# A change to a kernel

A Trainium2 kernel in raw Bass. Each change is traced through the code before it is run; then its result is given, and at the end why.

## The inputs

From the reference program:

~~~python
D_MODEL = 1024
BATCH = 1
SEQ = 512
DEPTH = 2
HEAD_DIM = 64
D_CONV = 512
D_LRU = 512
N_CONV_GROUPS = D_CONV // HEAD_DIM
N_LRU_HEADS = D_LRU // HEAD_DIM
D_MIX = D_CONV + D_LRU
D_IN = 3 * D_CONV + 2 * D_LRU
CONV_A_WIDTH = 3
CONV_B_WIDTH = 4
LRU_C = 8.0
D_FF = 3072
N_EXPERTS = 8
TOP_K = 2
D_FF_EXPERT = 3584
MOE_BLOCK = 128
N_DENSE = (DEPTH + 1) // 2
N_MOE = DEPTH // 2
EPS = 1e-6
kernel_name = "hymba_conv_rglru_moe_trunk"
_drawn_inputs = setup_inputs
def setup_inputs(seed: int = 0) -> dict:
    key = jax.random.key(seed)
    ks = jax.random.split(key, 24)
    f32 = jnp.float32
    def nrm(k, shape, fan_in):
        return jax.random.normal(k, shape, f32) * (fan_in ** -0.5)
    def gain(k, shape):
        return 1.0 + 0.05 * jax.random.normal(k, shape, f32)
    def small(k, shape):
        return 0.02 * jax.random.normal(k, shape, f32)
    u = jax.random.uniform(ks[10], (DEPTH, D_LRU), f32, 0.9, 0.999)
    s_root = u ** (1.0 / LRU_C)
    lam = jnp.log(s_root) - jnp.log1p(-s_root)
    return {
        "x": jax.random.normal(ks[0], (BATCH, SEQ, D_MODEL), f32),
        "norm_mix_g": gain(ks[1], (DEPTH, D_MODEL)),
        "w_in": nrm(ks[2], (DEPTH, D_MODEL, D_IN), D_MODEL),
        "conv_a_w": nrm(ks[3], (DEPTH, CONV_A_WIDTH, D_CONV), CONV_A_WIDTH),
        "conv_a_b": small(ks[4], (DEPTH, D_CONV)),
        "conv_b_w": nrm(ks[5], (DEPTH, CONV_B_WIDTH, D_LRU), CONV_B_WIDTH),
        "conv_b_b": small(ks[6], (DEPTH, D_LRU)),
        "lru_w_r": nrm(ks[7], (DEPTH, N_LRU_HEADS, HEAD_DIM, HEAD_DIM), HEAD_DIM),
        "lru_b_r": small(ks[8], (DEPTH, D_LRU)),
        "lru_w_i": nrm(ks[9], (DEPTH, N_LRU_HEADS, HEAD_DIM, HEAD_DIM), HEAD_DIM),
        "lru_b_i": small(ks[11], (DEPTH, D_LRU)),
        "lru_lambda": lam,
        "mix_out_g": gain(ks[12], (DEPTH, D_MIX)),
        "w_out": nrm(ks[13], (DEPTH, D_MIX, D_MODEL), D_MIX),
        "norm_ffn_g": gain(ks[14], (DEPTH, D_MODEL)),
        "ffn_w1": nrm(ks[15], (N_DENSE, D_MODEL, D_FF), D_MODEL),
        "ffn_w3": nrm(ks[16], (N_DENSE, D_MODEL, D_FF), D_MODEL),
        "ffn_w2": nrm(ks[17], (N_DENSE, D_FF, D_MODEL), D_FF),
        "router_w": nrm(ks[18], (N_MOE, D_MODEL, N_EXPERTS), D_MODEL),
        "expert_w1": nrm(ks[19], (N_MOE, N_EXPERTS, D_MODEL, D_FF_EXPERT), D_MODEL),
        "expert_w3": nrm(ks[20], (N_MOE, N_EXPERTS, D_MODEL, D_FF_EXPERT), D_MODEL),
        "expert_w2": nrm(ks[21], (N_MOE, N_EXPERTS, D_FF_EXPERT, D_MODEL), D_FF_EXPERT),
        "final_g": gain(ks[22], (D_MODEL,)),
    }
def setup_inputs(seed=0):
    import zlib
    import numpy as np
    out = dict(_drawn_inputs(seed))
    spreads = {}
    factors = {'lru_b_r': 4.31, 'lru_b_i': 5.647}
    for name, (base, spread) in spreads.items():
        noise = np.random.default_rng([zlib.crc32(name.encode()), seed]).standard_normal(out[name].shape)
        drawn = base * np.exp(spread * noise) if base else spread * noise
        out[name] = __import__('jax').numpy.asarray(drawn.astype(out[name].dtype))
    for name, factor in factors.items():
        out[name] = (out[name] * factor).astype(out[name].dtype)
    return out
~~~

## The kernel

This version passes the check below. Parts that the changes do not touch are left out, as marked.

~~~python
from contextlib import ExitStack
import concourse.bass as bass
from concourse import mybir
P = 128
F32 = mybir.dt.float32
F32R = mybir.dt.float32r
U32 = mybir.dt.uint32
I32 = mybir.dt.int32
ALU = mybir.AluOpType
ACT = mybir.ActivationFunctionType
AX = mybir.AxisListType.X
D = 1024
T = 512
KD = D // P
TB = T // P
# ... lines 16 to 18 left out
E = 8
# ... lines 20 to 22 left out
MIX_UNITS = 14
# ... lines 24 to 27 left out
WIN = 192
# ... lines 29 to 32 left out
LEAD = 5
MORE = (2 * T - 1) // WIN
DEEP = (T - 1) // WIN
VIS = E + MORE + 1
F0 = 2
FFN_BASE = MIX_UNITS
MIX1_BASE = FFN_BASE + 2 * 3 * FFN_G
MOE_BASE = MIX1_BASE + MIX_UNITS
# ... lines 41 to 46 left out
def build_program(nc, x, norm_mix_g, w_in, conv_a_w, conv_a_b, conv_b_w, conv_b_b, lru_w_r, lru_b_r,
                  lru_w_i, lru_b_i, lru_lambda, mix_out_g, w_out, norm_ffn_g, ffn_w1, ffn_w3, ffn_w2,
                  router_w, expert_w1, expert_w3, expert_w2, final_g, out):
    with ExitStack() as ctx:
# ... lines 51 to 57 left out
        XN = sb("XN", [P, 2, KD, T], F32R)
        RES = sb("RES", [P, TB, D], F32)
        OV = sb("OV", [P, 8192], F32)
        hid = sb("hid", [P, 2, 2 * HALF], F32R)
        ident = sb("ident", [P, P], F32)
# ... lines 63 to 67 left out
        RW = sb("RW", [P, KD, 2 * E], F32R)
# ... lines 69 to 71 left out
        addr = sb("addr", [P, 2, TB], U32)
        tok = sb("tok", [P, TB], U32)
        lists = sb("lists", [P, 2, VIS], U32)
        idx = sb("idx", [P, 2], U32)
        sizes = sb("sizes", [1, E], I32)
        table = sb("table", [1, 8], I32)
        PS = ctx.enter_context(nc.psum_tensor("PS", [P, 8, 512], F32))
        mhalf, eps1, tiny, warm = (small[:, i:i + 1] for i in range(4))
        Y = OV[:, 0:4096].rearrange("p (t n) -> p t n", t=KD)
        xc = OV[:, 4096:5120].rearrange("p (c n) -> p c n", c=2)
        sq = OV[:, 5632:6656].rearrange("p (c n) -> p c n", c=2)
        tT, tq, tS, tu = (OV[:, 5120 + 512 * i:5632 + 512 * i] for i in range(4))
        BD = OV[:, 7168:8192].rearrange("p (g j n) -> p g j n", g=2, j=JT)
        xt = OV[:, 0:2048].rearrange("p (b n) -> p b n", b=2)
        junk = OV[:, 2048:4096].rearrange("p (b n) -> p b n", b=2)
        gB = OV[:, 4096:5120]
        prow = OV[:, 5120:5248]
        XF = XN.rearrange("p a k n -> p (a k n)")
# ... lines 90 to 92 left out
        c1, s1, sl, c3, hm = (OV[:, 512 * i:512 * i + 512].rearrange("p (b n) -> p b n", b=2) for i in range(5))
        gath = OV[:, 2560:4608].rearrange("p (b n) -> p b n", b=2)
        yt = OV[:, 4608:6656].rearrange("p (b n) -> p b n", b=2)
        c1c = OV[:, 0:2048].rearrange("p (b n) -> p b n", b=2)
        sA, hM, sE, hE, tE = (OV[:, GROUP * i:GROUP * i + GROUP] for i in range(5))
        gF = OV[:, 7168:8192]
        rt = [OV[:, 6656 + 32 * i:6688 + 32 * i] for i in range(16)]
        r3 = [v.rearrange("p (b e) -> p b e", b=TB) for v in rt]
        eio = r3[15]
        vec = rt[14]
        m1, i1, m2, i2, gd, zero8 = (vec[:, a:b] for a, b in ((0, 4), (4, 8), (8, 12), (12, 16), (16, 20), (24, 32)))
        extra, cum, cumx, cbase = (rt[12][:, 8 * i:8 * i + 8] for i in range(4))
# ... lines 105 to 110 stand in the diff
        x_tok = nc.dram_tensor("x_tok", [T, D], F32)
        y_rows = nc.dram_tensor("y_rows", [VIS * WIN, D], F32)
        l_rows = nc.dram_tensor("l_rows", [WIN * VIS, 1], U32)
        names = """x0 x1 x2 x3 raw00 raw01 raw10 raw11 raw20 raw21 prm_in bd_in gB0_in gB_in gF_in rw_in
          const_ok bd_zero step prm_T prm_ok lam_exp sp_ok rw_hi rw_ok warm_up
          ss_done mean_done rs_done xt_done xT_done xhi_done xlo_done x_stored
          hi_done lo_done z_done xc_ready gr_used gc_used xa_used gate_done tr_done ti_done T_done S_done
          yout_done sq_done stat_done rt_done yn_done yhi_done ylo_done wout_done res_done
# ... lines 119 to 125 stand in the diff
            return v.rearrange("(k p) n -> p k n", p=P)
        win_v = [lanes(w_in[l]) for l in range(LAYERS)]
        wout_v = [lanes(w_out[l]) for l in range(LAYERS)]
# ... lines 129 to 133 left out
        done_at = {t: i for i, t in enumerate(Y_TILES[0] + Y_TILES[1])}
        def half(h):
            return slice(h * UNIT // 2, (h + 1) * UNIT // 2)
# ... lines 137 to 148 left out
        def first_windows(eng, visit):
            eng.wait_ge(s["sizes_ok"], 1)
            with eng.Fori(0, E) as v:
                c = eng.value_load(sizes[0:1, bass.ds(v, 1)], min_val=0, max_val=1)
# ... lines 153 to 156 left out
        def further_windows(eng, visit, *args):
            eng.wait_ge(s["table_ok"], 1)
            n_more = eng.value_load(table[0:1, 7:8], min_val=0, max_val=MORE)
            with eng.Fori(0, MORE) as j:
                with eng.If(j < n_more):
                    visit(j + E, *args)
# ... lines 163 to 166 left out
        def _(sp):
# ... lines 168 to 212 left out
            sp.wait_ge(s["table_ok"], 1)
# ... lines 214 to 229 left out
        def _(act):
# ... lines 231 to 245 left out
            def split(u0, du, q, halves=(0, 1)):
                r = u0 % RAW
                for h in halves:
                    act.wait_ge(s[f"raw{r}{h}"], q * 16 + 16 * (u0 // RAW + 1))
                    act.activation(whi[:, u0 % CONV, half(h)], raw[:, r, half(h)],
                                   ACT.Copy).then_inc(s["hi_done"], 1)
# ... lines 252 to 259 left out
            def x_hi(n):
# ... lines 261 to 263 left out
                act.activation(XN[:, 0, :, b * P:(b + 1) * P], src, ACT.Copy).then_inc(s["xhi_done"], 1)
# ... lines 265 to 298 left out
            def y_hi(l, t):
                act.wait_ge(s["yn_done"], 8 * l + done_at[t] + 1)
                act.activation(XN[:, 0, t, :], Y[:, t, :], ACT.Copy).then_inc(s["yhi_done"], 1)
            def mixer(l):
                for jj in range(2):
# ... lines 304 to 316 left out
                    act.activation(Y[:, 2 * jj:2 * jj + 2, :], PS[:, b:b + 2, :],
                                   ACT.Copy).then_inc(s["gc_used"], 1)
# ... lines 319 to 336 left out
            def hidden(u0, du, q, f0, df, n):
# ... lines 338 to 341 left out
                for i in range(4):
                    b, f = i % 2, f0 + i
                    act.wait_ge(s["w1_done"], df + (f + 1))
                    act.activation(c1[:, b, 0:n], PS[:, b, n:2 * n], ACT.Copy).then_inc(s["c1_done"], 1)
# ... lines 346 to 349 left out
                    act.activation(c3[:, b, 0:n], PS[:, 2 + b, n:2 * n], ACT.Copy).then_inc(s["c3_done"], 1)
# ... lines 351 to 353 left out
                    act.activation(hid[:, b, 0:n], hm[:, b, 0:n], ACT.Copy).then_inc(s["hh_done"], 1)
                    ahead(i, 2)
            def x_split(i):
                act.wait_ge(s["gT_done"], i * 2 + 1)
                for b in range(2):
                    act.activation(XH[:, 4 * b:4 * b + 4, :], PS[:, b, :].rearrange("p (k n) -> p k n", n=P),
                                   ACT.Copy).then_inc(s["ghi_done"], 1)
            def x_split_ext(i):
                act.wait_ge(s["gT_done"], i * 2 + 2)
                act.activation(XE[:, :, 0:EXT], e_T[:, :, 0:EXT], ACT.Copy).then_inc(s["ghi_done"], 1)
# ... lines 364 to 368 left out
            def silu(i, g, n, ext):
# ... lines 370 to 372 left out
                if ext:
                    act.activation(tE[0:EXT], PS[EXT:2 * EXT, 1, :], ACT.Copy).then_inc(s["e_up"], 1)
# ... lines 375 to 379 left out
            def gate_ext(i, g, n):
                act.wait_ge(s["unit_used"], i * UNITS + g * 6 + (CONV + n))
                act.activation(tE[0:EXT], PS[EXT:2 * EXT, 3, :], ACT.Copy).then_inc(s["e_gate"], 1)
# ... lines 383 to 388 left out
            def visit(i, ext):
# ... lines 390 to 417 left out
                if ext:
                    act.activation(yt[0:EXT, 1, :].rearrange("p (a n) -> p a n", a=2), PS[EXT:2 * EXT, 6:8, :],
                                   ACT.Copy).then_inc(s["y_part"], 1)
                else:
                    act.sem_inc(s["y_part"], 1)
                act.activation(yt[:, 0, :].rearrange("p (a n) -> p a n", a=2), PS[:, 4:6, :],
                               ACT.Copy).then_inc(s["y_evac"], 1)
                x_split_ext(i + 1)
                m_split(i, g, 9, 10)
            for l in range(LAYERS):
                if l:
                    act.wait_ge(s["zero_out"], 1)
# ... lines 430 to 432 left out
                if l == 0:
                    act.wait_ge(s["rw_in"], 16)
                    act.activation(RW[:, :, 0:E], praw, ACT.Copy).then_inc(s["rw_hi"], 1)
# ... lines 436 to 438 left out
                mixer(l)
                nxt = (FFN_BASE, MOE_BASE)[l]
                for i in range(2):
# ... lines 442 to 447 stand in the diff
                    act.activation(warm, mhalf, ACT.Silu).then_inc(s["warm_up"], 1)
# ... lines 449 to 457 stand in the diff
            act.activation(warm, mhalf, ACT.Silu).then_inc(s["warm_up"], 1)
            x_split(0)
# ... lines 460 to 466 left out
        def _(dve):
# ... lines 468 to 472 left out
            def step(ins):
                steps[0] += 1
                ins.then_inc(s["step"], 1)
                dve.wait_ge(s["step"], steps[0])
            def split(u0, du, halves=(0, 1)):
                w = u0 % CONV
                for h in halves:
                    dve.wait_ge(s["hi_done"], du * 2 + (2 * u0 + h + 1))
                    dve.tensor_tensor(wlo[:, w, half(h)], raw[:, u0 % RAW, half(h)], whi[:, w, half(h)].bitcast(F32),
                                      ALU.subtract).then_inc(s["lo_done"], 1)
            def mix_split(l, i):
                mix_gate(dve, l, i)
                split(base_of[l] + i, 0)
            def mean(n):
                dve.wait_ge(s["ss_done"], n + 1)
                dve.tensor_scalar(SM[:, 20 + n:21 + n], SM[:, n:n + 1], 1.0 / D, EPS, ALU.mult,
                                  ALU.add).then_inc(s["mean_done"], 1)
            def x_lo(n):
# ... lines 491 to 493 left out
                cols = slice(b * P, (b + 1) * P)
                dve.tensor_tensor(XN[:, 1, :, cols], src, XN[:, 0, :, cols].bitcast(F32),
                                  ALU.subtract).then_inc(s["xlo_done"], 1)
            def norm(q, add):
                for b in range(TB):
# ... lines 499 to 504 left out
                    if b >= 2:
                        dve.wait_ge(s["xT_done"], n - 1)
                        if q == 3:
                            dve.wait_ge(s["x_stored"], 16 * (b - 1))
                    dve.wait_ge(s["rs_done"], n + 1)
                    dve.scalar_tensor_tensor(xt[:, b % 2, :], RES[:, b, :], SM[:, 40 + n:41 + n], gB, ALU.mult,
                                             ALU.mult).then_inc(s["xt_done"], 1)
# ... lines 512 to 527 left out
            def lru(l, jj, c):
# ... lines 529 to 540 left out
                dve.tensor_tensor(Y[:, t, :], tS, Y[:, t, :], ALU.mult).then_inc(s["yout_done"], 1)
            def pair_norm(l, p):
                dve.wait_ge(s["rt_done"], 4 * l + p + 1)
                step(dve.reciprocal(PS[:, 6:8, :], PS[:, 6:8, :]))
                for c in range(2):
                    t = Y_TILES[p // 2][2 * (p % 2) + c]
                    g = C_MG + 8 * l + t
                    dve.scalar_tensor_tensor(Y[:, t, :], Y[:, t, :], prm[:, g:g + 1], PS[:, 6 + c, :], ALU.mult,
                                             ALU.mult).then_inc(s["yn_done"], 1)
# ... lines 550 to 553 left out
            def mixer(l):
                for jj in range(2):
# ... lines 556 to 585 left out
                    dve.tensor_tensor(Y[:, 2 * jj:2 * jj + 2, :], Y[:, 2 * jj:2 * jj + 2, :], PS[:, b:b + 2, :],
                                      ALU.mult).then_inc(s["yout_done"], 2)
# ... lines 588 to 598 left out
            def add_mixer(l):
                def add(b):
                    dve.wait_ge(s["wout_done"], TB * l + b + 1)
                    p = 2 * (b % 2)
                    dve.tensor_tensor(RES[:, b, :].rearrange("p (a n) -> p a n", a=2),
                                      RES[:, b, :].rearrange("p (a n) -> p a n", a=2), PS[:, p:p + 2, :],
                                      ALU.add).then_inc(s["res_done"], 1)
                return add
            def hidden(u0, du, f0, df, n):
# ... lines 608 to 611 left out
                for i in range(4):
# ... lines 613 to 622 left out
                    dve.tensor_tensor(hm[:, b, 0:n], hm[:, b, 0:n], sl[:, b, 0:n],
                                      ALU.mult).then_inc(s["hm_done"], 1)
# ... lines 625 to 702 left out
            def constants():
                dve.wait_ge(s["rw_hi"], 1)
                dve.tensor_tensor(RW[:, :, E:2 * E], praw, RW[:, :, 0:E].bitcast(F32),
                                  ALU.subtract).then_inc(s["rw_ok"], 1)
                step(dve.tensor_scalar(prm2[:, 0:16], prm[:, C_BR:C_BR + 16], 0.5, None, ALU.mult))
                step(dve.tensor_scalar(lamw[:, 16:24], lam, -2.0, 0.0, ALU.mult, ALU.max))
# ... lines 709 to 712 left out
                step(dve.tensor_tensor(sx, ye, r, ALU.mult))
                step(dve.tensor_tensor(s2, sx, sx, ALU.mult))
                step(dve.tensor_scalar(pl, s2, 1.0 / 17, None, ALU.mult))
                for k in range(15, 1, -2):
                    step(dve.scalar_tensor_tensor(pl, pl, 1.0 / k, s2, ALU.add, ALU.mult))
                step(dve.scalar_tensor_tensor(pl, pl, 1.0, sx, ALU.add, ALU.mult))
                dve.scalar_tensor_tensor(prm2[:, C_SP2:C_SP2 + 8], pl, 4.0, lamw[:, 16:24], ALU.mult,
# ... lines 720 to 723 left out
            dve.scalar_tensor_tensor(lamw[:, 0:8], lam, -1.0, lam, ALU.mult, ALU.max).then_inc(s["prm_ok"], 1)
            for l in range(LAYERS):
# ... lines 726 to 729 left out
                    constants()
                mixer(l)
                nxt = (FFN_BASE, MOE_BASE)[l]
# ... lines 733 to 741 stand in the diff
                        dve.wait_ge(s["w2_done"], F0 + (h + 1) * 2 * FFN_G)
                        for c in range(2):
                            r = RES[:, 2 * h + c, :].rearrange("p (a n) -> p a n", a=2)
                            dve.tensor_tensor(r, r, PS[:, 4 + 2 * c:6 + 2 * c, :],
                                              ALU.add).then_inc(s["y_evac"], 1)
            def each(v):
# ... lines 748 to 757 stand in the diff
                step(dve.scalar_tensor_tensor(eq, eio, -float(E), eq, ALU.add, ALU.mult))
                step(dve.tensor_reduce(i, eq, AX, ALU.min))
                step(dve.scalar_tensor_tensor(mask, eio, -float(E), each(i), ALU.add, ALU.is_equal))
            pick(L, m1, i1, k1)
            step(dve.tensor_scalar(L2, k1, -2.0, 1.0, ALU.mult, ALU.add))
            step(dve.scalar_tensor_tensor(L2, L2, BIG, L, ALU.mult, ALU.min))
            pick(L2, m2, i2, k2)
            sel0 = pre[:, 0:E]
            pre3 = pre.rearrange("p (b e) -> p b e", e=E)
            step(dve.tensor_tensor(r3[10], k1, k2, ALU.add))
            step(dve.memset(sel0, 0.0))
            for b in range(TB):
                ins = dve.tensor_tensor(pre3[:, b + 1, :], pre3[:, b, :], r3[10][:, b, :], ALU.add)
                if b < TB - 1:
                    step(ins)
            ins.then_inc(s["sel_ok"], 1)
            dve.wait_ge(s["sel_ok"], 1)
            dve.tensor_tensor(gd, m2, m1, ALU.subtract).then_inc(s["gd_ok"], 1)
            step(dve.memset(zero8, 0.0))
            step(dve.memset(yt[0:WIN - P, 1, :], 0.0))
            dve.wait_ge(s["pos_done"], 1)
            step(dve.tensor_copy(pos, PS[:, 1, 0:40]))
# ... lines 780 to 788 stand in the diff
            step(dve.tensor_tensor_scan(cum, extra, zero8, 0.0, ALU.add, ALU.add))
            step(dve.tensor_tensor(cumx, cum, extra, ALU.subtract))
            step(dve.tensor_scalar(cumx, cumx, float(E - 1), None, ALU.add))
            step(dve.tensor_tensor(cbase, cumx, r3[15][:, 0, :], ALU.subtract))
            w1m = eq
            step(dve.tensor_scalar(w1m, rank, float(WIN), None, ALU.is_ge))
            step(dve.tensor_copy(wn, w1m))
            for d in range(2, DEEP + 1):
                step(dve.scalar_tensor_tensor(wn, rank, float(WIN * d), wn, ALU.is_ge, ALU.add))
            step(dve.tensor_tensor(ad, wn, every(cbase), ALU.add))
            step(dve.tensor_tensor(ad, ad, w1m, ALU.mult))
            step(dve.tensor_tensor(ad, ad, eio, ALU.add))
            step(dve.scalar_tensor_tensor(wn, wn, -float(WIN), rank, ALU.mult, ALU.add))
            step(dve.scalar_tensor_tensor(ad, wn, float(VIS), ad, ALU.mult, ALU.add))
            for n, k in enumerate((k1, k2)):
                step(dve.tensor_tensor(eq, ad, k, ALU.mult))
                step(dve.tensor_reduce((i1, i2)[n], eq, AX, ALU.add))
                ins = dve.tensor_copy(addr[:, n, :], (i1, i2)[n])
                if n == 0:
                    step(ins)
            ins.then_inc(s["addr_ok"], 1)
            step(dve.memset(m1, 0.0))
            ev = rt[0]
            for j in range(MORE + 1):
                step(dve.tensor_scalar(eq[:, 0, :], cum, float(j), None, ALU.is_le))
                step(dve.tensor_reduce(ev[:, j:j + 1], eq[:, 0, :], AX, ALU.add))
            step(dve.tensor_scalar(ev[:, 0:MORE + 1], ev[:, 0:MORE + 1], float(E - 1), None, ALU.min))
            step(dve.tensor_copy(ev[:, 7:8], cum[:, E - 1:E]))
            if MORE + 1 < 7:
                step(dve.memset(ev[:, MORE + 1:7], 0.0))
            dve.tensor_copy(table[:, :], ev[0:1, 0:8]).then_inc(s["table_ok"], 1)
            dve.wait_ge(s["gate_exp"], 1)
# ... lines 821 to 828 stand in the diff
            dve.wait_ge(s["lo_done"], n_more * (2 * UNITS) + 2 * (MOE_BASE + E * UNITS + LEAD))
            dve.sem_inc(s["stream_end"], 1)
            dve.wait_ge(s["gF_in"], 16)
            for b in range(TB + 1):
                if b < TB:
                    g1, g2 = (raw[:, b % RAW, D * i:D * i + D] for i in range(2))
                    dve.wait_ge(s[f"fin{b}"], 32)
                    step(dve.scalar_tensor_tensor(RES[:, b, :], g1, gates[:, 0, b:b + 1], RES[:, b, :], ALU.mult,
                                                  ALU.add))
                    dve.scalar_tensor_tensor(RES[:, b, :], g2, gates[:, 1, b:b + 1], RES[:, b, :], ALU.mult,
                                             ALU.add).then_inc(s["fin_acc"], 1)
                    mean(4 * TB + b)
                if b:
                    n = 4 * TB + b - 1
                    dve.wait_ge(s["rs_done"], n + 1)
                    dve.scalar_tensor_tensor(RES[:, b - 1, :], RES[:, b - 1, :], SM[:, 40 + n:41 + n], gF, ALU.mult,
                                             ALU.mult).then_inc(s["fin_ready"], 1)
        @block.gpsimd
        def _(pool):
# ... lines 848 to 852 left out
            def gate_weights(l):
                for n, w in enumerate((lru_w_r, lru_w_i)):
# ... lines 855 to 861 left out
            made(pool.memset(ident[:, :], 0.0))
# ... lines 863 to 869 left out
            made(pool.memset(lists[:, :, :], 0))
            made(pool.iota(tok[:, :], pattern=[[P, TB]], base=0, channel_multiplier=1))
            pool.wait_ge(s["bd_zero"], k[0])
            made(pool.affine_select(out=ident[:, :], in_=ident[:, :], compare_op=ALU.not_equal, fill=1.0, base=0,
                                    pattern=[[-1, P]], channel_multiplier=1))
            made(pool.affine_select(out=tri[:, :], in_=tri[:, :], compare_op=ALU.is_gt, fill=0.0, base=0,
                                    pattern=[[1, P]], channel_multiplier=-1))
# ... lines 877 to 881 left out
            pool.sem_inc(s["const_ok"], 1)
# ... lines 883 to 890 left out
            pool.memset(gath[:, 0, :], 0.0).then_inc(s["list_zero"], 1)
            pool.wait_ge(s["list_zero"], 1)
            y_v = y_rows[:, :].rearrange("(s v) n -> s v n", v=VIS)
            l_v = l_rows[:, :].rearrange("(s v) one -> s (v one)", v=VIS)
            blocks = ((0, P), (P, WIN))
            zeros = gath[:, 0:1, :].broadcast_to([P, VIS - E, D])
            pool.dma_start(y_v[0:P, E:VIS, :], zeros).then_inc(s["y_stored"], 16)
            pool.dma_start(y_v[P:WIN, E:VIS, :], zeros[0:WIN - P]).then_inc(s["list_out"], 16)
            for a, b in blocks:
                pool.dma_start(l_v[a:b, :], gath[0:b - a, 0, 0:VIS].bitcast(U32)).then_inc(s["list_out"], 16)
# ... lines 901 to 905 left out
            pool.wait_ge(s["list_out"], 48)
            pool.sem_inc(s["zero_out"], 1)
# ... lines 908 to 910 left out
            pool.dma_start(gF, final_g.partition_broadcast(P)).then_inc(s["gF_in"], 16)
            pool.wait_ge(s["yout_done"], 14)
            gain(3, norm_ffn_g[1])
# ... lines 914 to 919 stand in the diff
                if b:
                    if b >= 2:
# ... lines 922 to 946 stand in the diff
                                            bass.IndirectOffsetOnAxis(idx[0:b - a, n:n + 1], 0)
                                            ).then_inc(s["gath_in"], 16)
            def visit(i):
                gather(i + 1)
                held(s["y_evac"], i * 2 + 6)
                for n, (a, b) in enumerate(blocks):
                    pool.dma_start(y_v[a:b, bass.ds(i, 1), :].rearrange("s v n -> s (v n)"),
# ... lines 954 to 960 stand in the diff
            pool.wait_ge(s["stream_end"], 1)
            for b in range(TB):
                if b >= RAW:
                    pool.wait_ge(s["fin_acc"], b - RAW + 1)
                for n in range(2):
                    pool.indirect_dma_start(raw[:, b % RAW, D * n:D * n + D], None, y_rows[:, :],
                                            bass.IndirectOffsetOnAxis(addr[:, n, b:b + 1], 0)
# ... lines 968 to 971 left out
        def _(pe):
# ... lines 973 to 975 left out
            def mm(out_, lhsT, rhs, start, stop):
                return pe.matmul(out_, lhsT, rhs, start=start, stop=stop, skip_group_check=True)
            def x_T(q, b):
                n = q * TB + b
                if b >= 2:
                    pe.wait_ge(s["xlo_done"], n - 1)
# ... lines 982 to 990 left out
                for k in range(KD):
                    ins = pe.transpose(PS[:, 4 + 2 * (b % 2) + k // 4, (k % 4) * P:(k % 4 + 1) * P],
                                       xt[:, b % 2, k * P:(k + 1) * P], ident[:, :])
                ins.then_inc(s["xT_done"], 1)
            def z_tile(l, i, c):
                w = (base_of[l] + i) % CONV
                o = PS[:, bank(i) + c, :]
                for k in range(KD):
                    a = slice(k * 256 + c * P, k * 256 + c * P + P)
                    mm(o, whi[:, w, a], XN[:, 0, k, :], k == 0, False)
                    mm(o, whi[:, w, a], XN[:, 1, k, :], False, False)
                    ins = mm(o, wlo[:, w, a], XN[:, 0, k, :], False, k == KD - 1)
# ... lines 1003 to 1015 left out
            def gate_mm(l, jj, c):
# ... lines 1017 to 1023 left out
                mm(PS[:, 4, :], BD[:, 0, j, :], xc[:, c, :], True, True)
                mm(PS[:, 5, :], BD[:, 1, j, :], xc[:, c, :], True, True).then_inc(s["gate_done"], 1)
            def stat(l, p):
                pe.wait_ge(s["sq_done"], 4 * l + p + 1)
                if p:
                    pe.wait_ge(s["yn_done"], 8 * l + 2 * p)
# ... lines 1030 to 1035 stand in the diff
                pe.wait_ge(s["xlo_done"], 8 * l + 4)
                for i in range(10):
                    z_waits(l, i)
# ... lines 1039 to 1048 left out
                for b, places in ((0, range(6)), (1, range(6)), (0, (6, 7)), (1, (6, 7)), (2, range(8)), (3, range(8))):
                    if places[0] == 0:
# ... lines 1051 to 1054 left out
                        else:
                            pe.wait_ge(s["res_done"], 4 * l + b - 1)
                    cols = slice(b * P, b * P + P)
                    for pos in places:
                        t = OUT_TILES[pos]
                        if b == 0:
                            if pos == 2:
                                stat(l, 3)
                            pe.wait_ge(s["ylo_done"], 8 * l + pos + 1)
                            pe.wait_ge(s["lo_done"], 2 * (base_of[l] + 10 + pos // 2 + 1))
                        w = (base_of[l] + 10 + pos // 2) % CONV
                        for xs, ws in ((0, whi), (0, wlo), (1, whi)):
                            for h in range(2):
                                a = (pos % 2) * D + h * 512
                                ins = mm(PS[:, 2 * (b % 2) + h, :], XN[:, xs, t, cols], ws[:, w, a:a + 512],
                                         pos == 0 and xs == 0 and ws is whi, pos == 7 and xs == 1)
                    if places[-1] == 7:
                        ins.then_inc(s["wout_done"], 1)
# ... lines 1073 to 1079 stand in the diff
                    u = u0 + 3 * (t // 2) + part
                    if b == 0:
                        pe.wait_ge(s["lo_done"], du * 2 + 2 * (u + 1))
# ... lines 1083 to 1085 left out
                    for k in range(KD):
                        a = slice(k * 256 + b * P, k * 256 + b * P + P)
                        mm(PS[:, bk, 0:2 * n], whi[:, w, a], XN[:, :, k, xo:xo + n], k == 0, False)
                        ins = mm(PS[:, bk, 0:n], wlo[:, w, a], XN[:, 0, k, xo:xo + n], False, k == KD - 1)
                    ins.then_inc(s[done], 1)
            def down(u0, du, f0, df, t, blocks, first, last):
# ... lines 1092 to 1097 left out
                for n, (lo, hi) in enumerate(blocks):
                    for xs, ws in ((0, whi), (0, wlo), (1, whi)):
                        for h in range(2):
                            a = b * D + h * 512
                            ins = mm(PS[:, 4 + 2 * n + h, :], hid[:, b, xs * HALF + lo:xs * HALF + hi], ws[:, w, a:a + 512],
                                     first and xs == 0 and ws is whi, last and xs == 1)
                ins.then_inc(s["w2_done"], 1)
            def channel_mixer(u0, du, f0, df, tiles, n, xo, free, between=None, early=None):
                blocks = ((0, P), (P, n)) if n > P else ((0, P),)
# ... lines 1107 to 1110 left out
                if early:
                    pe.wait_ge(s["xlo_done"], 8)
                if free is not None:
                    pe.wait_ge(s["y_evac"], free)
                down(u0, du, f0, df, 0, blocks, True, False)
                loops = (tiles - 4) // 4
                with pe.Fori(0, loops) as it:
                    for d in range(2, 6):
                        up(u0, it * 6 + du, f0, it * 4 + df, d, n, xo)
                        down(u0, it * 6 + du, f0, it * 4 + df, d - 1, blocks, False, False)
                for t in range(4 * loops + 2, tiles):
                    up(u0, du, f0, df, t, n, xo)
                    down(u0, du, f0, df, t - 1, blocks, False, False)
                if between:
                    between()
                down(u0, du, f0, df, tiles - 1, blocks, False, True)
            def gT(i):
                pe.wait_ge(s["gath_in"], i * 32 + 32)
                pe.wait_ge(s["a_free"], i * GROUPS + 1)
                for k in range(KD):
                    ins = pe.transpose(PS[:, k // 4, (k % 4) * P:(k % 4 + 1) * P], gath[:, 0, k * P:(k + 1) * P],
                                       ident[:, :])
# ... lines 1133 to 1159 left out
            def m_down(i, g, n0, first, last, ext):
                for q in range(2):
                    u = MOE_BASE + n0 + q
                    w = u % CONV
                    for j in range(2):
                        pe.wait_ge(s["lo_done"], i * (2 * UNITS) + g * 12 + (2 * u + j + 1))
                        t = 2 * q + j
                        ts = slice(t * P, (t + 1) * P)
                        opens, closes = first and t == 0, last and t == 3
                        for hs, ws in ((hidH, whi), (hidH, wlo), (hidL, whi)):
                            for h in range(2):
                                a = j * D + h * GROUP
                                ins = mm(PS[:, 4 + h, :], hs[:, ts], ws[:, w, a:a + GROUP],
                                         opens and hs is hidH and ws is whi, closes and hs is hidL)
                        if ext:
                            for ws in (whi, wlo):
                                for h in range(2):
                                    a = j * D + h * GROUP
                                    ins = mm(PS[:, 6 + h, :], hidE[:, ts], ws[:, w, a:a + GROUP],
                                             opens and ws is whi, closes and ws is wlo)
                    ins.then_inc(s["unit_used"], 1)
            def m_T(i, g, ext):
                pe.wait_ge(s["h_done"], i * GROUPS + g + 2)
                for t in range(4):
                    ins = pe.transpose(PS[:, 2, t * P:(t + 1) * P], hM[:, t * P:(t + 1) * P], ident[:, :])
                if ext:
                    for t in range(4):
                        ins = pe.transpose(PS[:, 3, t * P:(t + 1) * P], hE[:, t * P:(t + 1) * P], ident[:, :])
                ins.then_inc(s["T_ready"], 1)
            def m_group(i, g, ext, first):
# ... lines 1190 to 1193 left out
                if first:
                    pe.wait_ge(s["y_evac"], i * 2 + 4)
                m_down(i, g, 2, first, False, ext)
# ... lines 1197 to 1211 left out
            pe.wait_ge(s["const_ok"], 1)
            pe.transpose(PS[:, 4, 0:C_END], prow[0:C_END, :], ident[0:C_END, 0:C_END]).then_inc(s["prm_T"], 1)
            mixer(0)
            pe.wait_ge(s["xlo_done"], 6)
            pe.wait_ge(s["res_done"], 4)
            for h in range(2):
# ... lines 1218 to 1236 stand in the diff
            further_windows(pe, visit, True)
_INS = ["x", "norm_mix_g", "w_in", "conv_a_w", "conv_a_b", "conv_b_w", "conv_b_b", "lru_w_r", "lru_b_r",
        "lru_w_i", "lru_b_i", "lru_lambda", "mix_out_g", "w_out", "norm_ffn_g", "ffn_w1", "ffn_w3", "ffn_w2",
# ... lines 1240 to 1254 left out
~~~

## The check

Each version is built for the chip and then run in the instruction-level simulator with its race detector on. The run must end, and the outputs must be finite and agree with the reference within bounds. A version can fail by a data race, a semaphore race, a deadlock, NaN or inf, wrong values, a read of memory that it has not written, or a refusal by the build. The simulator fills memory that was never written with NaN and refuses most reads of bytes that still belong to an earlier tile.

## Change 1, to the kernel above

~~~diff
--- before.py
+++ after.py
@@ -105,6 +105,9 @@
         pre = OV[:, 6848:6888]
         pos = OV[:, 6912:6952]
         lamw = OV[:, 6656:6784]
+        LT = OV[:, 5632:6144]
+        S0 = OV[:, 4608:5376].rearrange("p (b n) -> p b n", b=TB)
+        slots, tokf = OV[:, 5376:5376 + WIN], OV[:, 5568:5568 + TB]
         praw = OV[:, 5248:5312].rearrange("p (k e) -> p k e", k=KD)
         e_T = PS[:, 2:4, :].rearrange("p a (k n) -> p (a k) n", n=P)
         h_T = PS[:, 3, :].rearrange("p (t n) -> p t n", n=P)
@@ -119,7 +122,7 @@
           w1_done w3_done w2_done c1_done s1_done sl_done c3_done s3_done hm_done hh_done hl_done
           unit_used a_free h_done T_ready hid_hi hid_ok e_up e_sum e_gate e_lin
           y_part y_evac gath_in gT_done ghi_done glo_done y_stored
-          log_done log_sb gd_ok gate_exp sel_ok pos_done addr_ok list_zero zero_out list_out lists_in idx_ok turns sizes_ok table_ok
+          log_done log_sb log_T first_sel first_list gd_ok gate_exp sel_ok pos_done addr_ok list_zero zero_out list_out lists_in idx_ok turns sizes_ok table_ok
           stream_end fin0 fin1 fin2 fin3 fin_acc fin_ready out_done""".split()
         s = {n: sem(n) for n in names}
         def lanes(v):
@@ -442,6 +445,10 @@
                     split(nxt + i, 0, 0)
                 norm(2 * l + 1, lambda b: (s["res_done"], l * TB + b + 1))
                 act.wait_ge(s["wout_done"], TB * (l + 1))
+                if l:
+                    for a, b in ((0, TB - 1), (TB - 1, TB)):
+                        act.wait_ge(s["log_done"], b)
+                        act.activation(LT[0:E, a * P:b * P], PS[0:E, a // 3, a * P:b * P], ACT.Copy).then_inc(s["log_sb"], 1)
                 for i in range(2, 3 if l == 0 else LEAD):
                     split(nxt + i, 0, 0)
                 if l == 0:
@@ -449,9 +456,6 @@
                     for h in range(2):
                         with act.Fori(0, FFN_G // 2) as g:
                             hidden(FFN_BASE + 3 + h * 3 * FFN_G, g * 6, g * 2, F0 + h * 2 * FFN_G, g * 4, HALF)
-            act.wait_ge(s["log_done"], 1)
-            act.activation(r3[0], PS[:, 0, 0:64].rearrange("p (b e) -> p b e", b=TB)[:, :, E:2 * E],
-                           ACT.Copy).then_inc(s["log_sb"], 1)
             act.wait_ge(s["gd_ok"], 1)
             act.activation(gates[:, 1, :], gd, ACT.Exp).then_inc(s["gate_exp"], 1)
             act.wait_ge(s["warm_up"], 1)
@@ -733,9 +737,8 @@
                 for i in range(2):
                     split(nxt + i, 0)
                 norm(2 * l + 1, add_mixer(l))
-                for i in range(2, 3 if l == 0 else LEAD):
-                    split(nxt + i, 0)
                 if l == 0:
+                    split(nxt + 2, 0)
                     for h in range(2):
                         with dve.Fori(0, FFN_G // 2) as g:
                             hidden(FFN_BASE + 3 + h * 3 * FFN_G, g * 6, F0 + h * 2 * FFN_G, g * 4, HALF)
@@ -748,10 +751,10 @@
                 return v.unsqueeze(2).broadcast_to([P, TB, E])
             def every(v):
                 return v.unsqueeze(1).broadcast_to([P, TB, E])
-            L, eq, k1, L2, k2 = r3[1], r3[2], r3[3], r3[4], r3[5]
-            dve.wait_ge(s["log_sb"], 1)
-            dve.wait_ge(s["const_ok"], 2)
-            step(dve.tensor_tensor(L, PS[:, 0, 0:64].rearrange("p (b e) -> p b e", b=TB)[:, :, 0:E], r3[0], ALU.add))
+            L = PS[:, 2, 0:TB * E].rearrange("p (b e) -> p b e", b=TB)
+            eq, k1, L2, k2 = r3[2], r3[3], r3[4], r3[5]
+            dve.wait_ge(s["log_T"], 1)
+            dve.wait_ge(s["const_ok"], 4)
             def pick(v, m, i, mask):
                 step(dve.tensor_reduce(m, v, AX, ALU.max))
                 step(dve.tensor_tensor(eq, v, each(m), ALU.is_equal))
@@ -780,9 +783,16 @@
             rank = pos[:, 0:32].rearrange("p (b e) -> p b e", b=TB)
             count = pos[:, 32:40]
             wn, ad = r3[11], r3[13]
+            for b in range(TB):
+                ins = dve.tensor_scalar(S0[:, b, :], slots, pos[:, E * b:E * b + 1], r3[10][:, b, 0:1],
+                                        ALU.is_equal, ALU.mult)
+            ins.then_inc(s["first_sel"], 1)
             step(dve.tensor_scalar(cum, count, float(P), None, ALU.is_gt))
             dve.tensor_copy(sizes[:, :], cum[0:1, :]).then_inc(s["sizes_ok"], 1)
             dve.wait_ge(s["sizes_ok"], 1)
+            dve.wait_ge(s["first_list"], 1)
+            dve.tensor_copy(idx[:, 0:1], PS[:, 3, 0:1])
+            dve.tensor_copy(idx[0:WIN - P, 1:2], PS[0:WIN - P, 3, 1:2]).then_inc(s["idx_ok"], 1)
             step(dve.tensor_scalar(extra, count, float(WIN), None, ALU.is_gt))
             for d in range(2, DEEP + 1):
                 step(dve.scalar_tensor_tensor(extra, count, float(WIN * d), extra, ALU.is_gt, ALU.add))
@@ -821,8 +831,11 @@
             step(dve.tensor_scalar(gates[:, 0, :], gates[:, 1, :], 1.0, None, ALU.add))
             step(dve.reciprocal(gates[:, 0, :], gates[:, 0, :]))
             step(dve.tensor_tensor(gates[:, 1, :], gates[:, 1, :], gates[:, 0, :], ALU.mult))
+            split(MOE_BASE + 2, 0)
             x_split(0)
             x_split_ext(0)
+            for i in range(3, LEAD):
+                split(MOE_BASE + i, 0)
             first_windows(dve, visit)
             further_windows(dve, visit, True)
             n_more = dve.value_load(table[0:1, 7:8], min_val=0, max_val=MORE)
@@ -914,6 +927,10 @@
             pool.wait_ge(s["yout_done"], 16)
             pool.iota(eio, pattern=[[0, TB], [1, E]], base=0, channel_multiplier=0,
                       allow_small_or_imprecise_dtypes=True).then_inc(s["const_ok"], 1)
+            pool.iota(slots, pattern=[[1, WIN]], base=0, channel_multiplier=0,
+                      allow_small_or_imprecise_dtypes=True).then_inc(s["const_ok"], 1)
+            pool.iota(tokf, pattern=[[P, TB]], base=0, channel_multiplier=1,
+                      allow_small_or_imprecise_dtypes=True).then_inc(s["const_ok"], 1)
             for b in range(TB + 1):
                 if b < TB:
                     rsqrt(3 * TB + b)
@@ -922,25 +939,14 @@
                         pool.wait_ge(s["x_stored"], 16 * (b - 1))
                     pool.wait_ge(s["xt_done"], 3 * TB + b)
                     pool.dma_start(x_tok[(b - 1) * P:b * P, :], xt[:, (b - 1) % 2, :]).then_inc(s["x_stored"], 16)
-            pool.wait_ge(s["addr_ok"], 1)
-            for n in range(2):
-                for b in range(TB):
-                    pool.indirect_dma_start(l_rows[:, :], bass.IndirectOffsetOnAxis(addr[:, n, b:b + 1], 0),
-                                            tok[:, b:b + 1], None).then_inc(s["list_out"], 16)
-            pool.wait_ge(s["list_out"], 48 + 16 * 2 * TB)
-            for n, (a, b) in enumerate(blocks):
-                pool.dma_start(lists[0:b - a, n, :], l_v[a:b, :]).then_inc(s["lists_in"], 16)
-            pool.wait_ge(s["lists_in"], 32)
-            pool.wait_ge(s["x_stored"], 16 * TB)
             def held(semaphore, value):
                 pool.wait_ge(semaphore, value)
                 pool.sem_inc(s["turns"], 1)
             def gather(v, first=False):
                 if not first:
                     held(s["gT_done"], v * 2)
-                pool.tensor_copy(idx[:, :], lists[:, :, 0] if first else
-                                 lists[:, :, bass.ds(v, 1)].rearrange("p b one -> p (b one)")
-                                 ).then_inc(s["idx_ok"], 1)
+                    pool.tensor_copy(idx[:, :], lists[:, :, bass.ds(v, 1)].rearrange("p b one -> p (b one)")
+                                     ).then_inc(s["idx_ok"], 1)
                 held(s["idx_ok"], 1 if first else v + 1)
                 for n, (a, b) in enumerate(blocks):
                     pool.indirect_dma_start(gath[0:b - a, n, :], None, x_tok[:, :],
@@ -954,7 +960,17 @@
                                    yt[0:b - a, n, :]).then_inc(s["y_stored"], 16)
                 held(s["y_stored"], i * 32 + 48)
                 held(s["gath_in"], i * 32 + 64)
+            pool.wait_ge(s["x_stored"], 16 * TB)
             gather(0, first=True)
+            pool.wait_ge(s["addr_ok"], 1)
+            for n in range(2):
+                for b in range(TB):
+                    pool.indirect_dma_start(l_rows[:, :], bass.IndirectOffsetOnAxis(addr[:, n, b:b + 1], 0),
+                                            tok[:, b:b + 1], None).then_inc(s["list_out"], 16)
+            pool.wait_ge(s["list_out"], 48 + 16 * 2 * TB)
+            for n, (a, b) in enumerate(blocks):
+                pool.dma_start(lists[0:b - a, n, :], l_v[a:b, :]).then_inc(s["lists_in"], 16)
+            pool.wait_ge(s["lists_in"], 32)
             with pool.Fori(0, E) as v:
                 visit(v)
             further_windows(pool, visit)
@@ -1030,6 +1046,14 @@
                 for c in range(2):
                     ins = mm(PS[:, 6 + c, :], groups[:, :], sq[:, c, :], True, True)
                 ins.then_inc(s["stat_done"], 1)
+            def router(b):
+                pe.wait_ge(s["xlo_done"], 3 * TB + b + 1)
+                cols = slice(b * P, b * P + P)
+                for k in range(KD):
+                    mm(PS[0:E, b // 3, cols], RW[:, k, 0:E], XN[:, 0, k, cols], k == 0, False)
+                    mm(PS[0:E, b // 3, cols], RW[:, k, E:2 * E], XN[:, 0, k, cols], False, False)
+                    ins = mm(PS[0:E, b // 3, cols], RW[:, k, 0:E], XN[:, 1, k, cols], False, k == KD - 1)
+                ins.then_inc(s["log_done"], 1)
             def mixer(l):
                 for b in range(TB):
                     x_T(2 * l, b)
@@ -1073,7 +1097,13 @@
                         if b:
                             x_T(2 * l + 1, b - 1)
                 if l:
+                    pe.wait_ge(s["rw_ok"], 1)
+                    pe.wait_ge(s["res_done"], 2 * TB - 1)
+                    router(0)
+                    router(1)
                     x_T(2 * l + 1, TB - 1)
+                    router(2)
+                    router(3)
             def up(u0, du, f0, df, t, n, xo):
                 b = t % 2
                 for part, done, free in ((0, "w1_done", "s1_done"), (1, "w3_done", "s3_done")):
@@ -1218,19 +1248,21 @@
                 channel_mixer(FFN_BASE + h * 3 * FFN_G, 0, F0 + h * 2 * FFN_G, 0, 2 * FFN_G, HALF, h * HALF,
                               2 * h if h else None, early=None if h else lambda: x_T(1, TB - 1))
             mixer(1)
-            pe.wait_ge(s["rw_ok"], 1)
-            pe.wait_ge(s["xlo_done"], 16)
-            pe.wait_ge(s["res_done"], 8)
+            pe.wait_ge(s["res_done"], 2 * TB)
             for b in range(TB):
-                c = 2 * E * b
-                for k in range(KD):
-                    mm(PS[:, 0, c:c + 2 * E], XN[:, 0, k, b * P:(b + 1) * P], RW[:, k, :], k == 0, False)
-                    ins = mm(PS[:, 0, c:c + E], XN[:, 1, k, b * P:(b + 1) * P], RW[:, k, 0:E], False, k == KD - 1)
-            ins.then_inc(s["log_done"], 1)
+                pe.wait_ge(s["log_sb"], 1 if b < TB - 1 else 2)
+                ins = pe.transpose(PS[:, 2, E * b:E * b + E], LT[0:E, b * P:b * P + P], ident[0:E, 0:E])
+            ins.then_inc(s["log_T"], 1)
             pe.wait_ge(s["sel_ok"], 1)
             mm(PS[:, 1, 0:32], tri[:, :], rt[10], True, False)
             mm(PS[:, 1, 0:32], ones[:, :], pre[:, 0:32], False, True)
             mm(PS[:, 1, 32:40], ones[:, :], pre[:, 32:40], True, True).then_inc(s["pos_done"], 1)
+            pe.wait_ge(s["first_sel"], 1)
+            for b in range(TB):
+                mm(PS[:, 3, 0:1], S0[:, b, 0:P], tokf[:, b:b + 1], b == 0, b == TB - 1)
+            for b in range(TB):
+                ins = mm(PS[0:WIN - P, 3, 1:2], S0[:, b, P:WIN], tokf[:, b:b + 1], b == 0, b == TB - 1)
+            ins.then_inc(s["first_list"], 1)
             gT(0)
             gT_ext(0)
             first_windows(pe, visit)
~~~

### Trace

1. Hunks in order.
- Views: `LT` = OV 5632:6144, `S0` = 4608:5376 (4×192 = 768), `slots` 5376:5568, `tokf` 5568:5572.
- Names: `log_T`, `first_sel`, `first_list` added.
- ACT: two copies of transposed logits from banks 0 and 1 into `LT`; the old copy into `r3[0]` is gone.
- DVE: splits of units +2..+4 moved behind the routing; `L` becomes PSUM bank 2; `const_ok` 4; `S0` built; `idx` written from bank 3.
- Pool: two iotas; list scatter moved after `gather(0)`, whose `idx` copy is gone.
- PE: `router(b)` in the layer 1 mixer tail, transposes into bank 2, list matmuls into bank 3.

2. Router banks. `router(0)` writes `PS[0:E, b // 3, cols]`, bank 0. Is DVE still reading it? `add(b)` reads banks `2 * (b % 2)` and the next: b=2 reads 0,1; b=3 reads 2,3. `pe.wait_ge(s["res_done"], 2 * TB - 1)` is 7: four of layer 0 plus `add(0..2)`. So only `add(3)` may be live, in banks 2 and 3. Blocks 0..2 land in bank 0, columns 0..383; block 3 in bank 1, columns 384..511. ACT's first copy waits `log_done` 3 and reads bank 0 while `router(3)` writes bank 1; its second waits 4 and reads bank 1. No shared bank.

3. Accumulation. Each block sets start only at k=0 of its first matmul and finishes 24 matmuls before the next block starts. The Trainium skill's PSUM page says a first matmul clears the bits of the whole bank in its quadrant but not the data; finished columns 0..127 keep their sums. Products are hi·hi, hi·lo, lo·hi, as before. Operands are `RW` [128,8] and `XN` [128,128], both F32R; the output is 8 partitions by 128, legal.

4. Could the new PE waits close a cycle? `router(0)` and `router(1)` need `xlo_done` 13 and 14, that is x_T of blocks 0 and 1, issued earlier in the loop by `x_T(2 * l + 1, b - 1)`. `res_done` 7 needs `wout_done` 7, already given. `wout_done` 8 is given before the routers, so `add(3)` can run. Then x_T(3,3) and `router(2)`, `router(3)` need 15 and 16. The order of x_lo inside DVE's `norm` is left out, but PE withholds only x_T(3,3), and blocks 0 and 1 do not depend on it unless norm puts block 3 ahead of them; x_T for b=3 itself waits `xlo_done` 14. ACT reaches its `log_done` wait only after its norm and `wout_done` 8, which PE gives. Open end: the left-out norm body.

5. `LT` overlaps `sq` and `tq`. `sq` is read by `stat(1,3)`, issued on PE during block 0 of w_out, before the routers; matmuls complete in order, so `log_done` covers it. The lru temporaries ended before Y fed w_out. Afterwards `memset(yt[0:WIN - P, 1, :])` clears OV 5632:6656 on partitions 0..63, over `LT`. DVE has then passed `dve.wait_ge(s["log_T"], 1)`, raised by the last transpose of `LT`. The overwrite is ordered.

6. `slots` and `tokf` lie in `tT` (5120:5632). Pool writes them after `yout_done` 16. Per layer two conv increments of 2 and four lru increments of 1 give 8, so 16 is the last. The printed lru ends with that increment, and `eio` in `tu` rests on the same wait. `sq` starts at 5632, above `tokf`. The norm's `xt`, `junk`, `gB` end at 5120. `S0` covers the upper half of `gB`, plus `prow` and `praw`: `gB` is last read by DVE's own norm, with many stepped instructions between; the other two were consumed in layer 0. `yt[:, 0, :]` over all of these is written only at the end of a visit, after the gather that follows `first_list`.

7. Transposes: `LT[0:E, 128 columns]` by `ident[0:E, 0:E]` gives [128,8] at columns 8b of bank 2, the form of the `prm_T` transpose. b=0..2 wait `log_sb` 1, b=3 waits 2; `res_done` 8 has freed banks 2 and 3. DVE then reads `L` with only one PSUM input per instruction: `L` with `each(m)` in SBUF, and `L2` (SBUF) with `L`. The removed add of `r3[0]` is replaced by the in-PSUM sum; `rt[0]` is later `ev`, written at 0..7 before `table` reads it.

8. The list values. `pos[:, E*b]` is the exclusive rank for expert 0 in block b. `S0[k,b,s]` = (s == rank)·selected; both pointer scalars are fp32. Matmul over k and b puts token number P·b+k at slot s; b=0 starts, b=3 stops. Column 0 takes slots 0..127, column 1 slots 128..191 on 64 partitions. The second group's start clears bits of bank 3 after the first group has ended, so no sum is lost. A slot without a token is 0, as the zero-filled `l_rows` gave. Ranks of 192 or more match no slot, and they belong to further windows. Values up to 511 times one are exact.

9. `idx`: the two DVE copies cast fp32 to U32; only the second increments `idx_ok`. Does that cover the first? The Trainium skill's tensor engine page calls VectorE strict FIFO, and the vector page has the next instruction start after the pipe drains. The last-only increment on `S0` rests on the same. The gather reads `idx[0:64, 1]`, exactly the rows written.

10. `idx_ok` counts: DVE gives 1; `gather(0)` holds for 1; `gather(1)` adds one by Pool and holds for 2; a middle v holds v+1. Pool adds nothing before its first wait, so no foreign increment meets it. `turns` is raised as often as before.

11. First gather: x_tok is covered by `x_stored` 64, kept in front. Its target 2560:4608 stops where `S0` starts; `junk` and `gB` were drained by xt. The list scatter follows with `addr_ok`, its `list_out` and `lists_in` waits intact before `visit(0)` reads column 1. DVE reaches `addr_ok` without needing Pool's list. gT_ext writes banks 2 and 3 only after gT(0)'s `gath_in` wait, hence after DVE's read of bank 3.

12. Moved splits: `lo_done` still grows in unit order. The names give three raw slots, so ACT's +3 and +4 reuse those of +0 and +1, split by DVE before the norm. +5 needs +2, split before `x_split(0)`. ACT's gate exponent waits `gd_ok`, which needs none of these. The lines of ACT between `x_split(0)` and the windows are left out.

13. Weighing: no certain fault appears. The riskiest new access is the zeroing of `yt` over `LT`, closed by `dve.wait_ge(s["log_T"], 1)`; next come the iotas in `tT`, closed by `yout_done` 16. Residual risk is in the left-out norm bodies and lru lines, and the unstepped DVE pair. The forecast is a pass.

Verdict before the run: it passes the check (chance of passing: 83 in 100).

### Result

The version passed the check. It also gave the right result on a Trainium2 chip.

## Why change 1 passed

A near version failed with a data race:

~~~text
PsumBankConflict: PSUM bank conflict (core 0): PE WRITE(PS) and the earlier Activation READ(PS) both use PSUM bank 0, partitions 0-31, and nothing orders them: the earlier instruction is Activation instruction #514 and engine PE is only synchronized with Activation instructions through #513.
Prior Instruction I-1308 : ACT Activation wait:S[log_done]>=3 out=[dt.float32@OV_set+5632:[[8192, 8], [1, 384]]] in=[dt.float32@PS_set:[[4096, 8], [1, 384]], 0, 1, 0] func=ActivationFunctionType.Copy  update:S[log_sb]++1
[cut]
~~~

From that version to this one:

~~~diff
--- before.py
+++ after.py
@@ -449,5 +449,5 @@
                     for a, b in ((0, TB - 1), (TB - 1, TB)):
                         act.wait_ge(s["log_done"], b)
-                        act.activation(LT[0:E, a * P:b * P], PS[0:E, 0, a * P:b * P], ACT.Copy).then_inc(s["log_sb"], 1)
+                        act.activation(LT[0:E, a * P:b * P], PS[0:E, a // 3, a * P:b * P], ACT.Copy).then_inc(s["log_sb"], 1)
                 for i in range(2, 3 if l == 0 else LEAD):
                     split(nxt + i, 0, 0)
@@ -1051,7 +1051,7 @@
                 cols = slice(b * P, b * P + P)
                 for k in range(KD):
-                    mm(PS[0:E, 0, cols], RW[:, k, 0:E], XN[:, 0, k, cols], k == 0, False)
-                    mm(PS[0:E, 0, cols], RW[:, k, E:2 * E], XN[:, 0, k, cols], False, False)
-                    ins = mm(PS[0:E, 0, cols], RW[:, k, 0:E], XN[:, 1, k, cols], False, k == KD - 1)
+                    mm(PS[0:E, b // 3, cols], RW[:, k, 0:E], XN[:, 0, k, cols], k == 0, False)
+                    mm(PS[0:E, b // 3, cols], RW[:, k, E:2 * E], XN[:, 0, k, cols], False, False)
+                    ins = mm(PS[0:E, b // 3, cols], RW[:, k, 0:E], XN[:, 1, k, cols], False, k == KD - 1)
                 ins.then_inc(s["log_done"], 1)
             def mixer(l):
~~~

The place most easily broken is the first logit copy. ACT waits only `log_done` 3, then reads three blocks of logits while PE may already be running `router(3)`, which needs `xlo_done` 16 and does not wait for this copy. `PS[0:E, b // 3, cols]` keeps the two apart: blocks 0 to 2 fill bank 0, columns 0 to 383, and block 3 goes to bank 1, columns 384 to 511. ACT reads the same `a // 3` bank, and touches bank 1 only after `log_done` 4. PE's later transposes into bank 2 wait for `log_sb`.

The near version put all four blocks in bank 0. Its message names an Activation Copy waiting `S[log_done]>=3`, reading 384 columns on 8 partitions, against a PE write to bank 0, partitions 0-31. The part shown does not name the PE instruction, but between `log_done` 3 and PE's own `log_sb` wait the printed code has PE write bank 0 only in `router(3)`. The columns are disjoint, but that does not help: the PSUM page's rule is that two engines must be kept apart by bank and quadrant, not by address, and the message applies it.

The other edge, `add(2)` reading banks 0 and 1 before the routers, is closed by `pe.wait_ge(s["res_done"], 2 * TB - 1)`, which is 7: four from layer 0 and three from layer 1.

The trace in hindsight. The forecast was right. Step 2 decided it: bank 0 against bank 1, with "No shared bank". Step 13 ranks the `yt` zeroing as riskiest, though the near run shows the bank split was.

Step 9 is false in "the next instruction start after the pipe drains": the vector page adds that an op which is not held starts earlier, and that the DRAIN is no data-visibility fence. The result shows the pair of `idx` copies accepted by the checker and right on the chip run; it proves no general rule.

Steps 4, 6 and 12 lean on left-out lines (the norm body, lru, the value of RAW read off semaphore names). The pass settles those doubts for the simulator. Recounted numbers (24 matmuls, 13 to 16, 768 columns) hold.

To carry over. When one engine starts evacuating PSUM blocks before another has written the last one, check that the remaining block lies in a different bank (or quadrant), or that its write is ordered after that evacuation, since unordered accesses to disjoint columns of one bank still collide.
